# Blocked FFN: weight buffers reassigned among the seven products and the opening of the product pipeline reordered on ACT and DVE

A Trainium2 kernel in raw Bass, reviewed for correctness before it was run.

## The reference

~~~python
import math
import jax, jax.numpy as jnp
from jax import lax
import numpy as np
D_MODEL = 1024
BATCH = 1
SEQ = 512
DEPTH = 2
N_MIXERS = 2
EPS = 1e-6
POOL_WINDOWS = (2, 4, 8, 16)
N_POOL_GROUPS = len(POOL_WINDOWS)
POOL_GROUP_DIM = D_MODEL // N_POOL_GROUPS
HEAD_DIM = 64
N_HEADS = D_MODEL // HEAD_DIM
D_ATTN = N_HEADS * HEAD_DIM
ATTN_PATTERNS = ((128, 1), (512, 4), (2048, 16))
N_ATTN_GROUPS = len(ATTN_PATTERNS)
HEAD_GROUPS = tuple(N_HEADS // N_ATTN_GROUPS + (1 if g < N_HEADS % N_ATTN_GROUPS else 0) for g in range(N_ATTN_GROUPS))
ROPE_THETA = 10000.0
D_FF = -(-8 * D_MODEL // (3 * 256)) * 256
N_POOL_LAYERS = (DEPTH + 1) // 2
N_ATTN_LAYERS = DEPTH // 2
NEG_INF = -1e30
def rmsnorm(x, g):
    xf = x.astype(jnp.float32)
    y = xf * lax.rsqrt(jnp.mean(xf * xf, axis=-1, keepdims=True) + EPS)
    return (y * g.astype(jnp.float32)).astype(x.dtype)
def rope(t):
    S, hd = t.shape[1], t.shape[-1]
    inv_freq = 1.0 / (ROPE_THETA ** (jnp.arange(0, hd, 2, dtype=jnp.float32) / hd))
    ang = jnp.arange(S, dtype=jnp.float32)[:, None] * inv_freq[None, :]
    ang = jnp.concatenate([ang, ang], axis=-1)[None, :, None, :]
    tf = t.astype(jnp.float32)
    t1, t2 = tf[..., : hd // 2], tf[..., hd // 2 :]
    rot = jnp.concatenate([-t2, t1], axis=-1)
    return (tf * jnp.cos(ang) + rot * jnp.sin(ang)).astype(t.dtype)
def pool_mixer(h, w_in, w_group, scale, w_out):
    B, S, _ = h.shape
    u = jnp.einsum('bsd,de->bse', h, w_in).reshape(B, S, N_POOL_GROUPS, POOL_GROUP_DIM)
    cs = jnp.cumsum(u.astype(jnp.float32), axis=1)
    pos = jnp.arange(S)
    outs = []
    for g, w in enumerate(POOL_WINDOWS):
        c = cs[:, :, g]
        lag = jnp.pad(c, ((0, 0), (w, 0), (0, 0)))[:, :S]
        cnt = jnp.minimum(pos + 1, w).astype(jnp.float32)[None, :, None]
        outs.append((c - lag) / cnt - u[:, :, g].astype(jnp.float32))
    p = jnp.stack(outs, axis=2).astype(h.dtype)
    z = jnp.einsum('bsgc,gce->bsge', p, w_group).reshape(B, S, D_MODEL) * scale
    return jnp.einsum('bsd,de->bse', z, w_out)
def dilated_window_attention(q, k, v, window, dilation):
    B, S, H, hd = q.shape
    w = window // dilation
    L = S // dilation
    nb = -(-L // w)
    Lp = nb * w
    def to_blocks(t):
        t = t.reshape(B, L, dilation, H, hd)
        t = jnp.pad(t, ((0, 0), (0, Lp - L), (0, 0), (0, 0), (0, 0)))
        return t.reshape(B, nb, w, dilation, H, hd)
    qb, kb, vb = to_blocks(q), to_blocks(k), to_blocks(v)
    def with_prev(t):
        prev = jnp.concatenate([jnp.zeros_like(t[:, :1]), t[:, :-1]], axis=1)
        return jnp.concatenate([prev, t], axis=2)
    kc, vc = with_prev(kb), with_prev(vb)
    s = jnp.einsum('bnqrhd,bnkrhd->bnrhqk', qb, kc).astype(jnp.float32)
    qi = jnp.arange(w)[:, None]
    kj = jnp.arange(2 * w)[None, :]
    dist = w + qi - kj
    key_idx = jnp.arange(nb)[:, None, None] * w - w + kj[None]
    mask = (dist >= 0)[None] & (dist <= w)[None] & (key_idx >= 0)
    s = jnp.where(mask[None, :, None, None], s, NEG_INF)
    m = jnp.max(s, axis=-1, keepdims=True)
    e = jnp.exp(s - m)
    den = jnp.sum(e, axis=-1, keepdims=True)
    p = (e / den).astype(v.dtype)
    o = jnp.einsum('bnrhqk,bnkrhd->bnqrhd', p, vc)
    lse = (m + jnp.log(den))[..., 0]
    lse = jnp.transpose(lse, (0, 1, 4, 2, 3))
    o = o.reshape(B, Lp, dilation, H, hd)[:, :L].reshape(B, S, H, hd)
    lse = lse.reshape(B, Lp, dilation, H)[:, :L].reshape(B, S, H)
    return o, lse
def attn_mixer(h, w_qkv, w_out):
    B, S, _ = h.shape
    qkv = jnp.einsum('bsd,de->bse', h, w_qkv).reshape(B, S, 3, N_HEADS, HEAD_DIM)
    q = rope(qkv[:, :, 0]) * jnp.asarray(HEAD_DIM ** -0.5, dtype=h.dtype)
    k = rope(qkv[:, :, 1])
    v = qkv[:, :, 2]
    outs, lses = [], []
    start = 0
    for (window, dilation), n_g in zip(ATTN_PATTERNS, HEAD_GROUPS):
        sl = slice(start, start + n_g)
        o_g, lse_g = dilated_window_attention(q[:, :, sl], k[:, :, sl], v[:, :, sl], window, dilation)
        outs.append(o_g)
        lses.append(jax.nn.logsumexp(lse_g, axis=-1) - math.log(n_g))
        start += n_g
    alpha = jax.nn.softmax(jnp.stack(lses, axis=-1), axis=-1)
    merged = jnp.concatenate(
        [o_g * (N_ATTN_GROUPS * alpha[:, :, g]).astype(o_g.dtype)[:, :, None, None] for g, o_g in enumerate(outs)],
        axis=2,
    ).reshape(B, S, D_ATTN)
    return jnp.einsum('bse,ed->bsd', merged, w_out)
def swiglu(h, w_gate, w_up, w_down):
    g = jnp.einsum('bsd,df->bsf', h, w_gate)
    u = jnp.einsum('bsd,df->bsf', h, w_up)
    return jnp.einsum('bsf,fd->bsd', jax.nn.silu(g) * u, w_down)
def first_inputs(seed: int = 0) -> dict:
    key = jax.random.key(seed)
    ks = jax.random.split(key, 14)
    f32 = jnp.float32
    nrm = lambda k, shape, fan_in: jax.random.normal(k, shape, f32) * (fan_in ** -0.5)
    return {
        "x": jax.random.normal(ks[0], (BATCH, SEQ, D_MODEL), f32),
        "norm_mix": 1.0 + 0.05 * jax.random.normal(ks[1], (DEPTH, D_MODEL), f32),
        "norm_ffn": 1.0 + 0.05 * jax.random.normal(ks[2], (DEPTH, D_MODEL), f32),
        "norm_final": 1.0 + 0.05 * jax.random.normal(ks[3], (D_MODEL,), f32),
        "pool_w_in": nrm(ks[4], (N_POOL_LAYERS, D_MODEL, D_MODEL), D_MODEL),
        "pool_w_group": nrm(ks[5], (N_POOL_LAYERS, N_POOL_GROUPS, POOL_GROUP_DIM, POOL_GROUP_DIM), POOL_GROUP_DIM),
        "pool_scale": 1.0 + 0.1 * jax.random.normal(ks[6], (N_POOL_LAYERS, D_MODEL), f32),
        "pool_w_out": nrm(ks[7], (N_POOL_LAYERS, D_MODEL, D_MODEL), D_MODEL),
        "attn_w_qkv": nrm(ks[8], (N_ATTN_LAYERS, D_MODEL, 3 * D_ATTN), D_MODEL),
        "attn_w_out": nrm(ks[9], (N_ATTN_LAYERS, D_ATTN, D_MODEL), D_ATTN),
        "ffn_w_gate": nrm(ks[10], (DEPTH, D_MODEL, D_FF), D_MODEL),
        "ffn_w_up": nrm(ks[11], (DEPTH, D_MODEL, D_FF), D_MODEL),
        "ffn_w_down": nrm(ks[12], (DEPTH, D_FF, D_MODEL), D_FF),
    }
def first_block(x, norm_mix, norm_ffn, norm_final, pool_w_in, pool_w_group, pool_scale, pool_w_out,
              attn_w_qkv, attn_w_out, ffn_w_gate, ffn_w_up, ffn_w_down):
    for i in range(DEPTH):
        h = rmsnorm(x, norm_mix[i])
        j = i // N_MIXERS
        if i % N_MIXERS == 0:
            y = pool_mixer(h, pool_w_in[j], pool_w_group[j], pool_scale[j], pool_w_out[j])
        else:
            y = attn_mixer(h, attn_w_qkv[j], attn_w_out[j])
        x = x + y
        h = rmsnorm(x, norm_ffn[i])
        x = x + swiglu(h, ffn_w_gate[i], ffn_w_up[i], ffn_w_down[i])
    return rmsnorm(x, norm_final)
MIX_WIDTH = D_MODEL
SGU_CHUNK = 128
SGU_WIDTH = MIX_WIDTH // 2
SGU_GROUPS = 4
SGU_GROUP_DIM = SGU_WIDTH // SGU_GROUPS
ATT_WIDTH = MIX_WIDTH - SGU_WIDTH
ATT_HEAD_DIM = 64
ATT_HEADS = ATT_WIDTH // ATT_HEAD_DIM
IDX_HEADS = 4
IDX_HEAD_DIM = 64
TOPK_MAX = 256
ROPE_THETA_2 = 500000.0
ROPE_FRACTION = 4
D_FF_2 = 2816
Q_BLOCK = 128
RMS_EPS = 1e-6
N_MOD = 9
OFF_SGU_U = 0
OFF_SGU_V = OFF_SGU_U + SGU_WIDTH
OFF_Q = OFF_SGU_V + SGU_WIDTH
OFF_K = OFF_Q + ATT_WIDTH
OFF_V = OFF_K + ATT_WIDTH
OFF_IQ = OFF_V + ATT_WIDTH
OFF_IK = OFF_IQ + IDX_HEADS * IDX_HEAD_DIM
OFF_IW = OFF_IK + IDX_HEAD_DIM
PROJ_WIDTH = OFF_IW + IDX_HEADS
def rms_norm(x, g):
    xf = x.astype(jnp.float32)
    y = xf * lax.rsqrt(jnp.mean(xf * xf, axis=-1, keepdims=True) + RMS_EPS)
    return (y * g.astype(jnp.float32)).astype(x.dtype)
def modulate(h, shift, scale):
    return h * (1 + scale[:, None, :]) + shift[:, None, :]
def swiglu_2(h, w_in, w_out):
    g, u = jnp.split(h @ w_in, 2, axis=-1)
    return (jax.nn.silu(g) * u) @ w_out
def rope_tables(positions, rot_dim):
    inv_freq = ROPE_THETA_2 ** (-jnp.arange(0, rot_dim, 2, dtype=jnp.float32) / rot_dim)
    ang = positions.astype(jnp.float32)[..., None] * inv_freq
    return jnp.cos(ang)[:, :, None, :], jnp.sin(ang)[:, :, None, :]
def partial_rope(x, cos, sin):
    half = cos.shape[-1]
    rot = 2 * half
    xr = x[..., :rot].astype(jnp.float32)
    x1, x2 = xr[..., :half], xr[..., half:]
    out = jnp.concatenate([x1 * cos - x2 * sin, x2 * cos + x1 * sin], axis=-1).astype(x.dtype)
    return jnp.concatenate([out, x[..., rot:]], axis=-1)
def chunked_sgu(u, v, w_s, b_s):
    B, S, _ = u.shape
    n_chunk = S // SGU_CHUNK
    v = v.reshape(B, n_chunk, SGU_CHUNK, SGU_GROUPS, SGU_GROUP_DIM)
    causal = jnp.tril(jnp.ones((SGU_CHUNK, SGU_CHUNK), dtype=bool))
    w = jnp.where(causal[None], w_s, 0).astype(v.dtype)
    mixed = jnp.einsum('gts,bnsgc->bntgc', w, v) + b_s.T[None, None, :, :, None].astype(v.dtype)
    return u * mixed.reshape(B, S, SGU_WIDTH)
def dsa_attention(q, k, v, qi, ki, wi):
    B, S = q.shape[0], q.shape[1]
    top_k = min(TOPK_MAX, S // 4)
    n_blk = S // Q_BLOCK
    def to_blocks(a):
        return a.reshape((B, n_blk, Q_BLOCK) + a.shape[2:]).swapaxes(0, 1)
    t_blocks = jnp.arange(S, dtype=jnp.int32).reshape(n_blk, Q_BLOCK)
    key_pos = jnp.arange(S, dtype=jnp.int32)
    ki_f = ki.astype(jnp.float32)
    scale = ATT_HEAD_DIM ** -0.5
    def one_block(args):
        qb, qib, wib, tb = args
        logits = jax.nn.relu(jnp.einsum('bqhd,bsd->bqhs', qib.astype(jnp.float32), ki_f))
        score = jnp.einsum('bqh,bqhs->bqs', wib.astype(jnp.float32), logits)
        causal = key_pos[None, :] <= tb[:, None]
        score = jnp.where(causal[None], score, -jnp.inf)
        _, idx = lax.top_k(score, top_k)
        valid = idx <= tb[None, :, None]
        kg = jax.vmap(lambda kb, ib: kb[ib])(k, idx)
        vg = jax.vmap(lambda vb, ib: vb[ib])(v, idx)
        s = jnp.einsum('bqhd,bqkhd->bhqk', qb, kg).astype(jnp.float32) * scale
        s = jnp.where(valid[:, None], s, -jnp.inf)
        p = jax.nn.softmax(s, axis=-1).astype(vg.dtype)
        return jnp.einsum('bhqk,bqkhd->bqhd', p, vg)
    out = lax.map(one_block, (to_blocks(q), to_blocks(qi), to_blocks(wi), t_blocks))
    return out.swapaxes(0, 1).reshape(B, S, ATT_WIDTH)
def token_mix(h, cos, sin, w_in, sgu_w, sgu_b, w_out):
    B, S, _ = h.shape
    p = h @ w_in
    u = jax.nn.gelu(p[..., OFF_SGU_U:OFF_SGU_V], approximate=False)
    va = jax.nn.gelu(p[..., OFF_SGU_V:OFF_Q], approximate=False)
    a_out = chunked_sgu(u, va, sgu_w, sgu_b)
    q = partial_rope(p[..., OFF_Q:OFF_K].reshape(B, S, ATT_HEADS, ATT_HEAD_DIM), cos, sin)
    k = partial_rope(p[..., OFF_K:OFF_V].reshape(B, S, ATT_HEADS, ATT_HEAD_DIM), cos, sin)
    v = p[..., OFF_V:OFF_IQ].reshape(B, S, ATT_HEADS, ATT_HEAD_DIM)
    qi = partial_rope(p[..., OFF_IQ:OFF_IK].reshape(B, S, IDX_HEADS, IDX_HEAD_DIM), cos, sin)
    ki = partial_rope(p[..., OFF_IK:OFF_IW][:, :, None, :], cos, sin)[:, :, 0, :]
    wi = p[..., OFF_IW:PROJ_WIDTH]
    b_out = dsa_attention(q, k, v, qi, ki, wi)
    return jnp.concatenate([a_out, b_out], axis=-1) @ w_out
def second_inputs(seed: int = 0) -> dict:
    key = jax.random.key(seed)
    ks = jax.random.split(key, 24)
    f32 = jnp.float32
    L, D = DEPTH, D_MODEL
    def nrm(k, shape, scale):
        return jax.random.normal(k, shape, f32) * scale
    x = jax.random.normal(ks[0], (BATCH, SEQ, D), f32)
    c = jax.random.normal(ks[1], (BATCH, D), f32)
    positions = (jnp.arange(SEQ, dtype=jnp.int32)[None, :]
                 + jax.random.randint(ks[2], (BATCH, 1), 0, 4096, dtype=jnp.int32))
    return {
        "x": x,
        "c": c,
        "positions": positions,
        "ada_w": nrm(ks[3], (L, D, N_MOD * D), 0.5 * D ** -0.5),
        "ada_b": nrm(ks[4], (L, N_MOD * D), 0.01),
        "norm_ffn1": 1.0 + nrm(ks[5], (L, D), 0.02),
        "ffn1_w_in": nrm(ks[6], (L, D, 2 * D_FF_2), D ** -0.5),
        "ffn1_w_out": nrm(ks[7], (L, D_FF_2, D), D_FF_2 ** -0.5),
        "norm_mix": 1.0 + nrm(ks[8], (L, D), 0.02),
        "mix_w_in": nrm(ks[9], (L, D, PROJ_WIDTH), D ** -0.5),
        "sgu_w": nrm(ks[10], (L, SGU_GROUPS, SGU_CHUNK, SGU_CHUNK), SGU_CHUNK ** -0.5),
        "sgu_b": 1.0 + nrm(ks[11], (L, SGU_GROUPS, SGU_CHUNK), 0.02),
        "mix_w_out": nrm(ks[12], (L, MIX_WIDTH, D), MIX_WIDTH ** -0.5),
        "norm_ffn2": 1.0 + nrm(ks[13], (L, D), 0.02),
        "ffn2_w_in": nrm(ks[14], (L, D, 2 * D_FF_2), D ** -0.5),
        "ffn2_w_out": nrm(ks[15], (L, D_FF_2, D), D_FF_2 ** -0.5),
        "final_norm": 1.0 + nrm(ks[16], (D,), 0.02),
    }
def second_block(x, c, positions, ada_w, ada_b, norm_ffn1, ffn1_w_in, ffn1_w_out,
              norm_mix, mix_w_in, sgu_w, sgu_b, mix_w_out,
              norm_ffn2, ffn2_w_in, ffn2_w_out, final_norm):
    cos, sin = rope_tables(positions, ATT_HEAD_DIM // ROPE_FRACTION)
    cos, sin = cos.astype(x.dtype), sin.astype(x.dtype)
    c_act = jax.nn.silu(c)
    for l in range(DEPTH):
        mod = c_act @ ada_w[l] + ada_b[l]
        sh1, sc1, g1, sh2, sc2, g2, sh3, sc3, g3 = jnp.split(mod, N_MOD, axis=-1)
        h = modulate(rms_norm(x, norm_ffn1[l]), sh1, sc1)
        x = x + 0.5 * g1[:, None, :] * swiglu_2(h, ffn1_w_in[l], ffn1_w_out[l])
        h = modulate(rms_norm(x, norm_mix[l]), sh2, sc2)
        x = x + g2[:, None, :] * token_mix(h, cos, sin, mix_w_in[l], sgu_w[l], sgu_b[l], mix_w_out[l])
        h = modulate(rms_norm(x, norm_ffn2[l]), sh3, sc3)
        x = x + 0.5 * g3[:, None, :] * swiglu_2(h, ffn2_w_in[l], ffn2_w_out[l])
    return rms_norm(x, final_norm)
def setup_inputs(seed=0):
    out = dict(first_inputs(seed))
    for name, value in second_inputs(seed + 1).items():
        if name != "x":
            out[name + "_2"] = value
    return out
def reference(
    x, norm_mix, norm_ffn, norm_final, pool_w_in, pool_w_group, pool_scale, pool_w_out,
    attn_w_qkv, attn_w_out, ffn_w_gate, ffn_w_up, ffn_w_down, c_2, positions_2, ada_w_2,
    ada_b_2, norm_ffn1_2, ffn1_w_in_2, ffn1_w_out_2, norm_mix_2, mix_w_in_2, sgu_w_2, sgu_b_2,
    mix_w_out_2, norm_ffn2_2, ffn2_w_in_2, ffn2_w_out_2, final_norm_2,
):
    x = first_block(
        x, norm_mix, norm_ffn, norm_final, pool_w_in, pool_w_group, pool_scale, pool_w_out,
        attn_w_qkv, attn_w_out, ffn_w_gate, ffn_w_up, ffn_w_down,
    )
    return second_block(
        x, c_2, positions_2, ada_w_2, ada_b_2, norm_ffn1_2, ffn1_w_in_2, ffn1_w_out_2,
        norm_mix_2, mix_w_in_2, sgu_w_2, sgu_b_2, mix_w_out_2, norm_ffn2_2, ffn2_w_in_2,
        ffn2_w_out_2, final_norm_2,
    )
_drawn_inputs = setup_inputs
def setup_inputs(seed=0):
    import zlib
    import numpy as np
    out = dict(_drawn_inputs(seed))
    spreads = {}
    factors = {'ada_b_2': 3.999,
     'norm_ffn1_2': 8.0,
     'norm_mix_2': 6.584,
     'sgu_b_2': 8.0,
     'norm_ffn2_2': 8.0,
     'final_norm_2': 2.73}
    for name, (base, spread) in spreads.items():
        noise = np.random.default_rng([zlib.crc32(name.encode()), seed]).standard_normal(out[name].shape)
        drawn = base * np.exp(spread * noise) if base else spread * noise
        out[name] = __import__('jax').numpy.asarray(drawn.astype(out[name].dtype))
    for name, factor in factors.items():
        out[name] = (out[name] * factor).astype(out[name].dtype)
    return out
~~~

## The kernel before

This version passed the check below.

Parts that the change does not touch are left out, as marked.

~~~python
from contextlib import ExitStack
import numpy as np
import concourse.bass as bass
from concourse import mybir
P = 128
S = 512
D = 1024
KC = D // P
NB = S // P
DFF = 2816
NF = DFF // P
HD = 64
EPS = 1e-6
NEG = -1e30
TAKEN = -3e38
SLAB = 1024
RAW = 4
SPL = 2
POOL_LO = (10, 23)
BLOCKED = (4, 5)
F32 = mybir.dt.float32
FR = mybir.dt.float32r
I32 = mybir.dt.int32
ACT = mybir.ActivationFunctionType
ALU = mybir.AluOpType
AX_X = mybir.AxisListType.X
POOL_WINDOWS = (2, 4, 8, 16)
HEAD_GROUPS = ((0, 6), (6, 11), (11, 16))
TOPK = 128
SGU_GROUPS = 4
IDX_HEADS = 4
N_MOD = 9
OFF_U, OFF_VA, OFF_Q, OFF_K, OFF_V, OFF_IQ, OFF_IK, OFF_IW = 0, 512, 1024, 1536, 2048, 2560, 2816, 2880
VEC_ROWS = {}
# ... lines 35 to 39 left out
N_VEC = _at
TRI = [64 * b * (b + 1) for b in range(NB + 1)]
def constants():
# ... lines 43 to 56 left out
    ang = np.tile(ang, (4, 1)).astype(np.float64)
# ... lines 58 to 91 left out
def program(nc, x, norm_mix, norm_ffn, norm_final, pool_w_in, pool_w_group, pool_scale, pool_w_out,
# ... lines 93 to 95 left out
    with ExitStack() as ctx:
        arena_at = (nc.sbuf_base + 31) // 32 * 32
        ctx.enter_context(nc.sbuf_tensor("arena", [P, 212480 // 4], F32))
        cursor = [arena_at]
        def place(name, shape, dt=F32, at=None):
            size = int(np.prod(shape[1:])) * 4
            if at is None:
                at = cursor[0]
# ... lines 104 to 136 left out
        REG_END = reg + 2 * NF * S * 4
# ... lines 138 to 147 left out
        T_AT = reg + NF * S * 4
# ... lines 149 to 151 left out
        s_tile = place("s_tile", [P, 4, 2, 4, S // 2], FR, at=T_AT + 3 * SLAB * 4)
        w_hi_more = place("w_hi_more", [P, 2, SLAB], FR, at=ada_at)
        w_lo_more = place("w_lo_more", [P, 2, SLAB], FR, at=ada_at + 2 * SLAB * 4)
        def layout(prefix, items):
            at, got = reg, {}
            for name, shape, dt in items:
                got[name] = place(prefix + name, shape, dt, at=at)
                at += (int(np.prod(shape[1:])) * (2 if dt == mybir.dt.bfloat16 else 4) + 31) // 32 * 32
            assert at <= REG_END, (prefix, at - REG_END)
            return got
# ... lines 162 to 170 left out
        BF = mybir.dt.bfloat16
# ... lines 172 to 194 left out
        SCORE_AT = reg + (16 + 4 + 6 + 4 + 4) * S * 4
# ... lines 196 to 204 left out
        UT_AT = reg + (16 + 4 + 6) * S * 4
# ... lines 206 to 210 left out
        bank = [ctx.enter_context(nc.psum_tensor(f"bank{i}", [P, S], F32)) for i in range(8)]
        def sem(name):
            return ctx.enter_context(nc.semaphore(name))
# ... lines 214 to 303 left out
        s_gain = sem("final_gain_loaded")
        s_wgt = sem("first_half_of_x_gained")
        s_ssq = sem("token_sum_of_squares_by_act")
        s_ynat2 = sem("y_first_half_scaled_by_act")
        s_t = sem("weight_block_sum_ready")
        s_evac = sem("product_copied_by_act")
        s_comb = sem("products_added")
        s_sil = sem("gate_activated")
        s_mul = sem("gate_times_up_ready")
        s_ssum = sem("h_block_sum_ready")
        s_shi = sem("h_block_sum_hi_ready")
        s_slo = sem("h_block_sum_lo_ready")
        def kview(w):
            return w.rearrange("(k p) c -> p k c", p=P)
        def pairs_of(w, col0, n_pairs):
            v = kview(w)
            return [v[:, 4 * half:4 * half + 4, col0 + 256 * j:col0 + 256 * j + 256]
                    for j in range(n_pairs) for half in range(2)]
        def down_slabs(w):
            v = kview(w)
            return [v[:, 2 * kk:2 * kk + 2, 512 * half:512 * half + 512] for half in range(2) for kk in range(NF // 2)]
        ROTATED = ("q", "k", "iq", "ik")
        A1_GROUPS = [(2, [(kind, 2 * j), (kind, 2 * j + 1)]) for kind in ("q", "k", "v") for j in range(4)]
        A2_GROUPS = [(2, [("iq", 0), ("iq", 1)]), (1, [("ik", 0)])]
        for kind in ("q", "k", "va", "u", "v"):
            A2_GROUPS += [(2, [(kind, 2 * j), (kind, 2 * j + 1)]) for j in range(2)]
        wg = pool_w_group[0].rearrange("g (k p) e -> p (g k) e", p=P)
        n_slabs, n_loads = 0, 0
        N0, R0 = {}, {}
        for name, n in [("pool_in", 8), ("group", 2), ("pool_out", 8), ("ffn0", 66), ("proj0", 24), ("out0", 8),
                        ("ffn1", 66), ("ffn2", 66), ("proj1", 23), ("out1", 8), ("ffn3", 66), ("ffn4", 66),
                        ("proj2", 23), ("out2", 8), ("ffn5", 66)]:
            N0[name], R0[name] = n_slabs, n_loads
            n_slabs += n + (30 if name in [f"ffn{f}" for f in BLOCKED] else 0)
            n_loads += n
        def load_of(n):
            return n - 30 * sum(n >= N0[f"ffn{f}"] + 74 for f in BLOCKED)
        def slab_of(r):
            return r + 30 * sum(r >= R0[f"ffn{f}"] + 44 for f in BLOCKED)
        def raw_slab(n):
            return raw[:, load_of(n) % RAW, :]
        PRODUCT_LOAD = {0: 0, 3: 2, 5: 3}
        PRODUCT_SUM = {1: 1, 2: 2, 4: 3, 6: 4}
        SLOT_BACK = (3, 3, 3, 7, 4, 4, 4)
        def product_slab(f, j):
            q = (0, 1, 2, 3, 0, 1, 2)[j]
            if q < 2:
                q = (N0[f"ffn{f}"] + q) % 2
                return w_hi[:, q, :], w_lo[:, q, :]
            return w_hi_more[:, q - 2, :], w_lo_more[:, q - 2, :]
        def order(f):
            return BLOCKED.index(f)
        gate_of = [ffn_w_gate[0], ffn_w_gate[1]] + [None] * 4
        up_of = [ffn_w_up[0], ffn_w_up[1]] + [None] * 4
        down_of = [ffn_w_down[0], ffn_w_down[1], ffn1_w_out_2[0], ffn2_w_out_2[0], ffn1_w_out_2[1], ffn2_w_out_2[1]]
        for f, w in ((2, ffn1_w_in_2[0]), (3, ffn2_w_in_2[0]), (4, ffn1_w_in_2[1]), (5, ffn2_w_in_2[1])):
            gate_of[f], up_of[f] = w[:, 0:DFF], w[:, DFF:2 * DFF]
        H0 = {name: 8 * i for i, name in enumerate(
            ["n0", "n1", "n2", "attn0", "n3", "n5", "n6", "attn1", "n7", "n8", "n9", "attn2", "n10"])}
        KEPT = [{2: "n5", 3: "n7", 4: "n8", 5: "n10"}[f] for f in BLOCKED]
        HT0 = {name: 8 * i for i, name in enumerate(["n5", "n6", "n7", "n8", "n9", "n10"])}
        SCALED_AFTER = {0: "n0", 1: "n1", 2: "n2", 3: "n3"}
        GAIN_ROW = {0: VEC_ROWS["norm_mix"], 1: VEC_ROWS["norm_ffn"], 2: VEC_ROWS["norm_mix"] + KC, 3: VEC_ROWS["norm_ffn"] + KC}
        X_BANKS = (2, 3, 4, 6)
        def nth(q):
            return q + 1 if q < 4 else q
        def sq_count(q, k):
            return 24 + 2 * k + q - 3 if q in (4, 5) else 8 * (q - 1) + k + 1
        def sum_count(q, k):
            return 7 * (q - 1) + k if q < 4 else (21 + 2 * (k - 1) + q - 3 if q < 6 else 6 * q - 3 + k)
        OT0 = [0, 8, 12]
        SPREAD_BANKS = (6, 7, 4, 5)
        ON0 = [0, 9, 17]
        OUT_BANK = {"pool_out": 4, "out0": 0, "out1": 0, "out2": 0}
        STEP_BANKS = (0, 1, 6, 7)
        MIX_BANKS = (0, 1, 6)
        TILE_U = 15
        SGU_AT = {20: (0, 1), 22: (2, 3)}
        ROUNDS = {12: 1, 13: 1, 14: 2, 15: 3, 16: 3, 17: 2, 18: 2, 19: 2}
        LAST_ROUNDS = {20: 1, 21: 5, 22: 2}
        MIX_ROUNDS = range(0, 8)
        assert sum(ROUNDS.values()) == TOPK // 8 == sum(LAST_ROUNDS.values()) + len(MIX_ROUNDS)
        V0 = [0, 8, 12]
        ACT0 = {"pool": 0} | {f: 8 + NF * f for f in range(6)}
        A0 = []
        for pair_at in range(0, HEAD_GROUPS[0][1], 2):
            for h in (pair_at, pair_at + 1):
                A0.append((h, 0, [(4 * h, 0, 0, 0, P, 0), (4 * h + 1, P, 0, P, 2 * P, P)]))
            for h in (pair_at, pair_at + 1):
                A0.append((h, 3, [(4 * h + 2, 2 * P, P, 0, 2 * P, P), (4 * h + 3, 3 * P, 2 * P, 2 * P, 2 * P, P)]))
        for g in (1, 2):
            for h in range(*HEAD_GROUPS[g]):
                A0.append((h, 0, [(4 * h + r, r * P, r * P, r * P, P, (2 + g) * P) for r in range(4)]))
        LAST_STEP = {h: s for s, (h, _, _) in enumerate(A0)}
        DONE_AT = {s: h for h, s in LAST_STEP.items()}
        V_EARLY = 6
        V_STEP = {12: 6, 15: 7}
        DILATED = HEAD_GROUPS[0][1]
        O_VECTOR = (6, 8, 10, 12)
        ATT = [dict(nh=16, u0=0, h0=0, nu=len(A0), b=a1), dict(nh=8, u0=len(A0), h0=16 - len(O_VECTOR), p0=16, nu=32, b=a2),
# ... lines 404 to 418 left out
        for name in N0:
            AT0[name], DT0[name] = a, d
            if name == "pool_in":
                a += 8
            elif name.startswith("ffn") and int(name[3:]) not in BLOCKED:
                a += NF
                d += NF
# ... lines 426 to 432 left out
        FILL_END = (range(at, at + 2), range(at + 2, 32))
        OUT_SPLIT = {u + 1: s // 8 + 2 for u in FILL for s in FILL[u] if s % 8 == 7 and s < 24}
        PART_AT = {u + 1: s // 4 for u in FILL for s in FILL[u] if s % 4 == 3}
        RING = []
# ... lines 437 to 440 left out
        RING_AT = {entry: i for i, entry in enumerate(RING)}
        def ring_bank(kind, n):
            return bank[2 + RING_AT[kind, n] % 2]
        INDEX_SLOTS = (7, 9, 11)
# ... lines 445 to 601 left out
        PHASE_LD = [64, 64 + 64, 64 + 128]
        @block.scalar
        def _(act):
            steps = [0]
            def link(ins):
                steps[0] += 1
                ins.then_inc(s_act, 1)
                act.wait_ge(s_act, steps[0])
            def split_hi(nb, i=0):
                if nb >= n_slabs:
                    return
# ... lines 613 to 662 left out
                else:
                    act.wait_ge(s_mean, nth(q) - 1)
                    nc.scalar.activation(sd4[:, 0, :], bank[7][:, 0:NB], ACT.Sqrt, bias=small[:, 65:66]).then_inc(s_sd, 1)
                if shift is not None and shift % 72 != 24:
                    silu_table()
                base = H0[hname]
                for k in range(KC):
                    act.wait_ge(s_htmp, HT0[hname] + k + 1)
                    src = h_f[:, k, :] if hname in KEPT else work[:, k % 4, :]
                    if shift is None:
                        nc.scalar.activation(h_hi[:, k, :], src, ACT.Copy).then_inc(s_hhi, 1)
                    else:
                        if k == 0:
                            act.wait_ge(s_mod, 18 if shift < 72 else 36)
                        nc.scalar.activation(h_hi[:, k, :], src, ACT.Identity,
                                             bias=mod[:, shift + k:shift + k + 1]).then_inc(s_hhi, 1)
            def residual_squares(q, ks):
                for k in ks:
                    square_chunk(q, k)
                    if q == 4:
                        square_chunk(5, k)
                    if q in SCALED_AFTER:
                        gained_hi(q, k)
            def act_his(f, kk):
                m = N0[f"ffn{f}"] + 4 + 63
                act.wait_ge(s_mul, 22 * order(f) + 2 * kk + 2)
                if kk < 3:
                    act.wait_ge(s_lo, m + (1, 4, 6)[kk] + 1)
                else:
                    for c in (2 * kk, 2 * kk + 1):
                        act.wait_ge(s_used, m + (1, 2, 4, 5)[(c - 6) // 4] + 1)
                for c in (2 * kk, 2 * kk + 1):
                    nc.scalar.activation(act_hi[:, c, :], act_f[:, c, :], ACT.Copy).then_inc(s_ahi, 1)
            def blocked_ffn(f):
                n, r, o = N0[f"ffn{f}"], R0[f"ffn{f}"], order(f)
                shift = {2: 0, 3: 48, 4: 72, 5: 120}[f]
                l, which = shift // 72, shift % 72 // 48
                def product_hi(p, j, i):
                    m = n + 4 + 7 * p + j
                    if j in PRODUCT_LOAD:
                        x = r + 4 + 4 * p + PRODUCT_LOAD[j]
                        act.wait_ge(s_load[x % RAW], 16 * (x // RAW + 1) + 32 * i)
                        src = raw[:, x % RAW, :]
                    else:
                        act.wait_ge(s_t, 40 * o + 4 * p + PRODUCT_SUM[j] + 8 * i)
                        src = t_sum[j][:]
                    if p == 0 and j < 2 and isinstance(i, int) and i == 0:
                        act.wait_ge(s_used, n + 2 + j + 1)
                    else:
                        act.wait_ge(s_used, m - SLOT_BACK[j] + 1 + 14 * i)
                    nc.scalar.activation(product_slab(f, j)[0], src, ACT.Copy).then_inc(s_hi, 1)
                def sum_hi(x):
                    act.wait_ge(s_ssum, 4 * o + x + 1)
                    if x > 1:
                        nc.scalar.activation(s_tile[:, x, 0], sum_f[:, x], ACT.Copy).then_inc(s_shi, 1)
                        return
                    for k in range(4):
                        add = shift_sums[:, l, which, k:k + 1] if x == 0 else mod[:, shift + 4 + k:shift + 5 + k]
                        nc.scalar.activation(s_tile[:, x, 0, k, :], sum_f[:, x, k, :], ACT.Identity, bias=add).then_inc(s_shi, 1)
                def body(p, i, last=False):
                    m, e, muls = n + 4 + 7 * p, 30 * o + 3 * p, 22 * o + 2 * (p + 1)
                    one = bank[(1 + p) % 2]
                    act.wait_ge(s_used, m + 1 + 14 * i)
                    act.wait_ge(s_mul, muls - 1 + 4 * i)
                    nc.scalar.activation(work[:, 0, :], one[:], ACT.Copy).then_inc(s_evac, 1)
                    product_hi(p, 3, i)
                    if last:
                        act_his(f, 0)
                    act.wait_ge(s_used, m + 2 + 14 * i)
                    act.wait_ge(s_mul, muls + 4 * i)
                    nc.scalar.activation(work[:, 1, :], bank[2][:], ACT.Copy).then_inc(s_evac, 1)
                    product_hi(p, 4, i)
                    act.wait_ge(s_used, m + 3 + 14 * i)
                    nc.scalar.activation(work[:, 2, :], one[:], ACT.Copy).then_inc(s_evac, 1)
                    product_hi(p, 5, i)
                    product_hi(p, 6, i)
                    act.wait_ge(s_comb, e + 1 + 6 * i)
                    nc.scalar.activation(work[:, 0, :], work[:, 0, :], ACT.Silu).then_inc(s_sil, 1)
                    if last:
                        act_his(f, 1)
                        split_hi(n + 74)
                        act_his(f, 2)
                        split_hi(n + 75)
                    else:
                        product_hi(p + 1, 0, i)
                        product_hi(p + 1, 1, i)
                    act.wait_ge(s_used, m + 7 + 14 * i)
                    nc.scalar.activation(work[:, 3, :], one[:], ACT.Silu).then_inc(s_sil, 1)
                    if not last:
                        product_hi(p + 1, 2, i)
                split_hi(n + 2)
                sum_hi(0)
                sum_hi(1)
                split_hi(n + 3)
                for c in range(2):
                    act.wait_ge(s_used, n + 2)
                    act.wait_ge(s_hlo, H0[{2: "n5", 3: "n7", 4: "n8", 5: "n10"}[f]] + KC)
                    nc.scalar.activation(work[:, c, :], bank[c][:], ACT.Silu).then_inc(s_sil, 1)
                sum_hi(2)
                sum_hi(3)
                for j in range(3):
                    product_hi(0, j, 0)
                with act.Fori(0, 4) as i:
                    body(0, i)
                    body(1, i)
                body(0, 4)
                body(1, 4, True)
            def ffn(f, q_next):
                nb, at, dt, aa = N0[f"ffn{f}"], AT0[f"ffn{f}"], DT0[f"ffn{f}"], ACT0[f]
                def body(i, first=False):
                    split_hi(nb + 2, i)
                    split_hi(nb + 3, i)
                    if first:
                        deviation(2 * f + 1)
                    for c in range(2):
                        if f < 2:
                            act.wait_ge(s_gate, NF * f + c + 1 + 2 * i)
                            nc.scalar.activation(work[:, c, :], work[:, c, :], ACT.Silu).then_inc(s_actT, 1)
                        else:
                            act.wait_ge(s_used, nb + 2 + 4 * i)
                            nc.scalar.activation(work[:, c, :], bank[c][:], ACT.Silu).then_inc(s_actT, 1)
                    split_hi(nb + 4, i)
                    split_hi(nb + 5, i)
                    for c in range(2):
                        act.wait_ge(s_dveT, dt + c + 1 + 2 * i)
                        nc.scalar.activation(act_hi[:, bass.ds(i * 2 + c, 1), :], work[:, 2 + c:3 + c, :], ACT.Copy).then_inc(s_ahi, 1)
                if f in BLOCKED:
                    blocked_ffn(f)
                    nb += 30
                else:
                    if f < 2:
                        body(0, True)
                    with act.Fori(1 if f < 2 else 0, NF // 2) as i:
                        body(i)
                for s in range(22):
                    if f in BLOCKED and s + 3 < NF // 2:
                        act_his(f, s + 3)
                    if s < 21:
                        split_hi(nb + 44 + s + 2)
                    if f in (2, 4) and s in (17, 19):
                        j = (s - 17) // 2
                        act.wait_ge(s_tab, f - 2 + j + 1)
                        nc.scalar.activation(side["cos"][:, j, :], side["cos"][:, j, :], ACT.Sin).then_inc(s_sin, 1)
                    if 12 <= s < 16 and q_next is not None:
                        residual_squares(q_next, (s - 12,))
                if q_next is None:
                    return
                if q_next not in SCALED_AFTER:
                    root_table()
                residual_squares(q_next, (4, 5, 6))
                split_hi(nb + 67)
                residual_squares(q_next, (7,))
            def out_phase(name, q_next):
                nb = N0[name]
                for j in range(4):
                    split_hi(nb + 2 * j + 2)
                    split_hi(nb + 2 * j + 3)
                    residual_squares(q_next, (2 * j, 2 * j + 1))
            def out_rest(name, q_next):
                nb = N0[name]
                root_table()
                split_hi(nb + 5)
                for j in range(4):
                    if j < 3:
                        split_hi(nb + 6 + j)
                    residual_squares(q_next, (2 * j,))
                    if j == 3:
                        split_hi(nb + 9)
                    residual_squares(q_next, (2 * j + 1,))
            def project(m, groups, bufs):
# ... lines 833 to 843 left out
                for g, (slabs, tiles) in enumerate(groups + [(0, [])]):
# ... lines 845 to 848 left out
                    for j in range(slabs):
# ... lines 850 to 852 left out
                        if slot < 23:
                            split_hi(n + 2 + j)
                        elif m == 0:
                            nc.scalar.activation(scratch1[:], small[:, 65:66], ACT.Exp)
# ... lines 857 to 926 left out
            def mix(m):
# ... lines 928 to 955 left out
                for u in range(nu):
# ... lines 957 to 966 left out
                    if u == 0:
                        split_hi(out + 1)
                    if u in OUT_SPLIT:
                        split_hi(out + OUT_SPLIT[u])
                    if u in (10, 18, 26):
                        repeat_coefs(u // 8 - 1)
# ... lines 973 to 978 left out
            def dilated_attention():
# ... lines 980 to 1006 left out
                for s in range(n_steps):
                    if s in V_STEP:
                        split_v(V_STEP[s])
                    if s == 9:
                        split_hi(N0["out0"] + 1)
                    act.wait_ge(s_masked, s + 1)
                    if s >= 2:
# ... lines 1014 to 1046 left out
            nb = N0["pool_in"]
            split_hi(nb)
            act.wait_ge(s_setup, 1)
            link(nc.scalar.activation(vec[:], bank[5][:, 0:N_VEC], ACT.Copy))
            for k in range(KC):
                gained_hi(0, k)
                if k == 1:
                    split_hi(nb + 1)
                if k in (2, 3, 4, 5):
                    token_squares(k - 2)
                if k == 5:
                    first_deviation()
            split_hi(nb + 2)
            link(nc.scalar.activation(adab[:], bank[5][:, P:P + 2 * N_MOD * KC], ACT.Copy))
            split_hi(nb + 3)
            nc.scalar.activation(cact[:], vec[:, VEC_ROWS["c"]:VEC_ROWS["c"] + KC], ACT.Silu).then_inc(s_vec, 1)
            for j in range(4):
                if j < 3:
                    split_hi(nb + 4 + 2 * j)
                for n, c in enumerate((6 - 2 * j, 7 - 2 * j)):
                    act.wait_ge(s_win, 2 * j + n + 1)
                    nc.scalar.activation(p_hi[:, c, :], pP[:, n, :], ACT.Copy).then_inc(s_phi, 1)
                if j < 3:
                    split_hi(nb + 5 + 2 * j)
            nb = N0["group"]
            for j in range(2):
                split_hi(nb + j + 2)
                for c in range(4 - 4 * j, 8 - 4 * j):
                    act.wait_ge(s_used, nb + j + 1)
# ... lines 1076 to 1117 left out
        def _(dve):
            steps = [0]
            V = nc.vector
# ... lines 1121 to 1189 left out
                    dve.wait_ge(s_ahi, ACT0[f] + c + 1)
                    V.tensor_tensor(act_lo[:, c, :], act_f[:, c, :], act_hi[:, c, :].bitcast(F32), ALU.subtract).then_inc(s_alo, 1)
            def blocked_ffn(f):
                n, r, o = N0[f"ffn{f}"], R0[f"ffn{f}"], order(f)
                shift = {2: 0, 3: 48, 4: 72, 5: 120}[f]
                l, which = shift // 72, shift % 72 // 48
                def loaded(p, x, i):
                    a = r + 4 + 4 * p + x
                    dve.wait_ge(s_load[a % RAW], 16 * (a // RAW + 1) + 32 * i)
                    return raw[:, a % RAW, :]
                def weight_sum(p, j, i):
                    t = 40 * o + 4 * p + 8 * i
                    if j == 1:
                        low, up = loaded(p, 0, i), loaded(p, 1, i)
                        ins = V.tensor_tensor(t_sum[1][:], up, low, ALU.subtract)
                    elif j == 2:
                        up = loaded(p, 3, i)
                        dve.wait_ge(s_t, t + 1)
                        ins = V.tensor_tensor(t_sum[2][:], up, t_sum[1][:], ALU.subtract)
                    elif j == 4:
                        up, low = loaded(p, 3, i), loaded(p, 1, i)
                        ins = V.tensor_tensor(t_sum[4][:], up, low, ALU.subtract)
                    else:
                        up = loaded(p, 2, i)
                        dve.wait_ge(s_t, t + 2)
                        ins = V.tensor_tensor(t_sum[6][:], up, t_sum[2][:], ALU.subtract)
                    ins.then_inc(s_t, 1)
                def product_lo(p, j, i):
                    dve.wait_ge(s_hi, n + 4 + 7 * p + j + 1 + 14 * i)
                    src = raw[:, (r + 4 + 4 * p + PRODUCT_LOAD[j]) % RAW, :] if j in PRODUCT_LOAD else t_sum[j][:]
                    hi, lo = product_slab(f, j)
                    V.tensor_tensor(lo, src, hi.bitcast(F32), ALU.subtract).then_inc(s_lo, 1)
                def sum_lo(x):
                    if x > 1:
                        dve.wait_ge(s_shi, 10 * o + 8 + x - 1)
                        V.tensor_tensor(s_tile[:, x, 1], sum_f[:, x], s_tile[:, x, 0].bitcast(F32), ALU.subtract).then_inc(s_slo, 1)
                        return
                    for k in range(4):
                        dve.wait_ge(s_shi, 10 * o + 4 * x + k + 1)
                        add = shift_sums[:, l, which, k:k + 1] if x == 0 else mod[:, shift + 4 + k:shift + 5 + k]
                        V.scalar_tensor_tensor(out=s_tile[:, x, 1, k, :], in0=sum_f[:, x, k, :], scalar=add,
                                               in1=s_tile[:, x, 0, k, :].bitcast(F32), op0=ALU.add, op1=ALU.subtract).then_inc(s_slo, 1)
                def body(p, i, last=False):
                    m, e, b = n + 4 + 7 * p, 30 * o + 3 * p, p + 1
                    one = bank[(1 + p) % 2]
                    sil = 22 * o + 2 * b
                    def add(at, src, j, copied, nth_sum):
                        dve.wait_ge(s_evac, e + copied + 6 * i)
                        dve.wait_ge(s_used, m + j + 1 + 14 * i)
                        V.tensor_tensor(work[:, at, :], work[:, at, :], src[:], ALU.add).then_inc(s_comb, 1)
                    def times(at, other, half):
                        dve.wait_ge(s_sil, sil + half + 1 + 4 * i)
                        dve.wait_ge(s_comb, e + 3 + 6 * i)
                        V.tensor_tensor(act_f[:, bass.ds(i * 4 + 2 * b, 2), 256 * half:256 * half + 256],
                                        work[:, at, :].rearrange("p (c s) -> p c s", c=2),
                                        work[:, other, :].rearrange("p (c s) -> p c s", c=2), ALU.mult).then_inc(s_mul, 1)
                    product_lo(p, 3, i)
                    weight_sum(p, 6, i)
                    product_lo(p, 4, i)
                    if last:
                        act_los(f, 0)
                    product_lo(p, 5, i)
                    add(0, bank[3], 3, 1, 1)
                    product_lo(p, 6, i)
                    add(1, one, 4, 2, 2)
                    if last:
                        act_los(f, 1)
                        split_lo(n + 74)
                    else:
                        weight_sum(p + 1, 1, i)
                        product_lo(p + 1, 0, i)
                    add(2, bank[2], 5, 3, 3)
                    times(0, 2, 0)
                    if last:
                        act_los(f, 2)
                        split_lo(n + 75)
                    else:
                        product_lo(p + 1, 1, i)
                        weight_sum(p + 1, 2, i)
                        product_lo(p + 1, 2, i)
                        weight_sum(p + 1, 4, i)
                    times(3, 1, 1)
                def block(k0, q0):
                    return h_f[:, k0:k0 + 4, q0:q0 + 256]
                split_lo(n + 2)
                V.tensor_tensor(sum_f[:, 0], block(0, 256), block(4, 256), ALU.add).then_inc(s_ssum, 1)
                dve.wait_ge(s_ssum, 4 * o + 1)
                V.tensor_tensor(sum_f[:, 1], sum_f[:, 0], block(0, 0), ALU.subtract).then_inc(s_ssum, 1)
                split_lo(n + 3)
                V.tensor_tensor(sum_f[:, 2], block(0, 0), block(0, 256), ALU.subtract).then_inc(s_ssum, 1)
                dve.wait_ge(s_ssum, 4 * o + 2)
                V.tensor_tensor(sum_f[:, 3], block(4, 0), sum_f[:, 1], ALU.subtract).then_inc(s_ssum, 1)
                sum_lo(0)
                sum_lo(1)
                weight_sum(0, 1, 0)
                sum_lo(2)
                sum_lo(3)
                weight_sum(0, 2, 0)
                product_lo(0, 0, 0)
                for c in range(2):
                    dve.wait_ge(s_sil, 22 * o + c + 1)
                    dve.wait_ge(s_used, n + 4)
                    V.tensor_tensor(act_f[:, c, :], work[:, c, :], bank[2 + c][:], ALU.mult).then_inc(s_mul, 1)
                product_lo(0, 1, 0)
                product_lo(0, 2, 0)
                weight_sum(0, 4, 0)
                with dve.Fori(0, 4) as i:
                    body(0, i)
                    body(1, i)
                body(0, 4)
                body(1, 4, True)
            def ffn(f, q_next, gate):
                nb, at, dt, aa = N0[f"ffn{f}"], AT0[f"ffn{f}"], DT0[f"ffn{f}"], ACT0[f]
                late = 1 if f < 2 else 0
                done = N_MOD * f - late
                def ada_half(i, half):
                    dve.wait_ge(s_adaload[half], 16 * (done + 1) + 16 * i)
                    for j in range(4):
                        k = 4 * half + j
                        if k:
                            dve.wait_ge(s_adastep, 8 * done + k + 8 * i)
                        w = ada_w[:, half, j, :]
                        if k == 0:
                            ins = V.tensor_scalar(ada_acc[:], w, cact[:, 0:1], None, ALU.mult)
                        else:
                            ins = V.scalar_tensor_tensor(out=ada_acc[:], in0=w, scalar=cact[:, k:k + 1], in1=ada_acc[:],
                                                         op0=ALU.mult, op1=ALU.add)
                        ins.then_inc(s_adastep, 1)
                def body(i, ada, first=False):
                    split_lo(nb + 2, i)
                    if ada:
                        ada_half(i, 0)
                    split_lo(nb + 3, i)
                    if first:
                        rstd_columns(2 * f + 1)
                        dve.wait_ge(s_spread, 2 * f + 2)
                        V.tensor_copy(rstd_all[:], bank[6][:]).then_inc(s_wide, 1)
                        dve.wait_ge(s_wide, f + 1)
                    if f < 2:
                        for c in range(2):
                            dve.wait_ge(s_used, nb + 2 + 4 * i)
                            V.tensor_tensor(work[:, c, :], bank[c][:], rstd_all[:], ALU.mult).then_inc(s_gate, 1)
                    if ada:
                        ada_half(i, 1)
                    if ada:
                        dve.wait_ge(s_adastep, 8 * done + 8 + 8 * i)
                        V.transpose(ada_turned[:].rearrange("p b r -> p (b r)"), ada_acc[:]).then_inc(s_adaturn, 1)
                        dve.wait_ge(s_adaturn, done + 1 + i)
                        V.tensor_reduce(ada_cols[:], ada_turned[:], AX_X, ALU.add).then_inc(s_adacols, 1)
                    split_lo(nb + 4, i)
                    split_lo(nb + 5, i)
                    dve.wait_ge(s_alo, aa + 2 * i)
# ... lines 1342 to 1725 left out
            def out_rest(name, q_next, gate):
                nb, e = N0[name], 8 * (int(name[3:]) - 1) + 4
                split_lo(nb + 5)
                for j in range(4):
# ... lines 1730 to 1747 left out
            def dilated_attention():
# ... lines 1749 to 1772 left out
                F = bufs["fine"]
# ... lines 1774 to 1925 left out
        def _(pe):
            T = nc.tensor
# ... lines 1928 to 2015 left out
            def blocked_ffn(f, hname):
# ... lines 2017 to 2024 left out
                def product(p, j, i):
                    m, e, b = n + 4 + 7 * p + j, 30 * o + 3 * p, p + 1
                    one = bank[(1 + p) % 2]
                    dst = (one, bank[2], one, bank[3], one, bank[2], one)[j]
                    pe.wait_ge(s_lo, m + 1 + 14 * i)
                    if j == 0:
# ... lines 2031 to 2037 left out
                    else:
                        pe.wait_ge(s_evac, e + {2: 1, 5: 2, 4: 3}[j] + 6 * i)
                    if isinstance(i, int) and i == 0 and p == 0 and j in (1, 2, 4, 5):
                        pe.wait_ge(s_slo, 10 * o + {1: 4, 2: 8, 4: 9, 5: 10}[j])
                    hi, lo = (t.rearrange("p (k c) -> p k c", c=256) for t in product_slab(f, j))
# ... lines 2043 to 2065 left out
            def ffn(f, hname):
# ... lines 2067 to 2069 left out
                def body(i, ada, first=False):
# ... lines 2071 to 2088 left out
                    if ada:
                        pe.wait_ge(s_adacols, done + 1 + i)
                        if f or not isinstance(i, int):
                            pe.wait_ge(s_mod, done + i)
                        T.matmul(bank[5][:, 0:S // 32], quarter_sum[:], ada_cols[:], start=True, stop=True).then_inc(s_adamm, 1)
# ... lines 2094 to 2517 left out
_INS = ['x', 'norm_mix', 'norm_ffn', 'norm_final', 'pool_w_in', 'pool_w_group', 'pool_scale', 'pool_w_out',
# ... lines 2519 to 2521 left out
_CONSTS = ['squares', 'rope', 'masks', 'small']
def kernel(**inputs):
# ... lines 2524 to 2530 left out
    for name in _INS + _CONSTS:
        a = _np.ascontiguousarray(inputs[name] if name in inputs else consts[name])
        arrays[f"in_{name}_dram"] = a
        args.append(nc.dram_tensor(f"in_{name}_dram", a.shape, _mybir.dt.from_np(a.dtype), kind="ExternalInput").ap())
    out = nc.dram_tensor("out_0_dram", (1, S, D), F32, kind="ExternalOutput").ap()
# ... lines 2536 to 2539 left out
~~~

## The change

The two blocked feed-forward layers compute most gate and up tiles with seven block products per pair, after one ordinary pair of tiles. The change gives products 0, 1, 4 and 5 the extra buffers `w_hi_more`/`w_lo_more`, and products 2, 3 and 6 the regular `w_hi`/`w_lo` slots. The first two products then need not wait for the ordinary slabs to leave their slots. ACT and DVE use this freedom to prepare the first products between the last ordinary splits and the activation block sums, so that PE has less to wait for at the start of the products.

~~~diff
--- before.py
+++ after.py
@@ -346,12 +346,12 @@
         PRODUCT_SUM = {1: 1, 2: 2, 4: 3, 6: 4}
         SLOT_BACK = (3, 3, 3, 7, 4, 4, 4)
         def product_slab(f, j):
             q = (0, 1, 2, 3, 0, 1, 2)[j]
-            if q < 2:
-                q = (N0[f"ffn{f}"] + q) % 2
+            if q > 1:
+                q = (N0[f"ffn{f}"] + 3 - q) % 2
                 return w_hi[:, q, :], w_lo[:, q, :]
-            return w_hi_more[:, q - 2, :], w_lo_more[:, q - 2, :]
+            return w_hi_more[:, q, :], w_lo_more[:, q, :]
         def order(f):
             return BLOCKED.index(f)
         gate_of = [ffn_w_gate[0], ffn_w_gate[1]] + [None] * 4
         up_of = [ffn_w_up[0], ffn_w_up[1]] + [None] * 4
@@ -705,10 +705,11 @@
                         src = raw[:, x % RAW, :]
                     else:
                         act.wait_ge(s_t, 40 * o + 4 * p + PRODUCT_SUM[j] + 8 * i)
                         src = t_sum[j][:]
-                    if p == 0 and j < 2 and isinstance(i, int) and i == 0:
-                        act.wait_ge(s_used, n + 2 + j + 1)
+                    if p == 0 and j < 3 and isinstance(i, int) and i == 0:
+                        if j == 2:
+                            act.wait_ge(s_used, n + 4)
                     else:
                         act.wait_ge(s_used, m - SLOT_BACK[j] + 1 + 14 * i)
                     nc.scalar.activation(product_slab(f, j)[0], src, ACT.Copy).then_inc(s_hi, 1)
                 def sum_hi(x):
@@ -750,19 +751,20 @@
                     nc.scalar.activation(work[:, 3, :], one[:], ACT.Silu).then_inc(s_sil, 1)
                     if not last:
                         product_hi(p + 1, 2, i)
                 split_hi(n + 2)
+                product_hi(0, 0, 0)
                 sum_hi(0)
+                split_hi(n + 3)
                 sum_hi(1)
-                split_hi(n + 3)
+                product_hi(0, 1, 0)
                 for c in range(2):
                     act.wait_ge(s_used, n + 2)
                     act.wait_ge(s_hlo, H0[{2: "n5", 3: "n7", 4: "n8", 5: "n10"}[f]] + KC)
                     nc.scalar.activation(work[:, c, :], bank[c][:], ACT.Silu).then_inc(s_sil, 1)
                 sum_hi(2)
+                product_hi(0, 2, 0)
                 sum_hi(3)
-                for j in range(3):
-                    product_hi(0, j, 0)
                 with act.Fori(0, 4) as i:
                     body(0, i)
                     body(1, i)
                 body(0, 4)
@@ -1232,9 +1234,9 @@
                 def body(p, i, last=False):
                     m, e, b = n + 4 + 7 * p, 30 * o + 3 * p, p + 1
                     one = bank[(1 + p) % 2]
                     sil = 22 * o + 2 * b
-                    def add(at, src, j, copied, nth_sum):
+                    def add(at, src, j, copied):
                         dve.wait_ge(s_evac, e + copied + 6 * i)
                         dve.wait_ge(s_used, m + j + 1 + 14 * i)
                         V.tensor_tensor(work[:, at, :], work[:, at, :], src[:], ALU.add).then_inc(s_comb, 1)
                     def times(at, other, half):
@@ -1248,18 +1250,18 @@
                     product_lo(p, 4, i)
                     if last:
                         act_los(f, 0)
                     product_lo(p, 5, i)
-                    add(0, bank[3], 3, 1, 1)
+                    add(0, bank[3], 3, 1)
                     product_lo(p, 6, i)
-                    add(1, one, 4, 2, 2)
+                    add(1, one, 4, 2)
                     if last:
                         act_los(f, 1)
                         split_lo(n + 74)
                     else:
                         weight_sum(p + 1, 1, i)
                         product_lo(p + 1, 0, i)
-                    add(2, bank[2], 5, 3, 3)
+                    add(2, bank[2], 5, 3)
                     times(0, 2, 0)
                     if last:
                         act_los(f, 2)
                         split_lo(n + 75)
@@ -1274,26 +1276,26 @@
                 split_lo(n + 2)
                 V.tensor_tensor(sum_f[:, 0], block(0, 256), block(4, 256), ALU.add).then_inc(s_ssum, 1)
                 dve.wait_ge(s_ssum, 4 * o + 1)
                 V.tensor_tensor(sum_f[:, 1], sum_f[:, 0], block(0, 0), ALU.subtract).then_inc(s_ssum, 1)
+                product_lo(0, 0, 0)
                 split_lo(n + 3)
+                weight_sum(0, 1, 0)
+                sum_lo(0)
                 V.tensor_tensor(sum_f[:, 2], block(0, 0), block(0, 256), ALU.subtract).then_inc(s_ssum, 1)
+                product_lo(0, 1, 0)
                 dve.wait_ge(s_ssum, 4 * o + 2)
                 V.tensor_tensor(sum_f[:, 3], block(4, 0), sum_f[:, 1], ALU.subtract).then_inc(s_ssum, 1)
-                sum_lo(0)
                 sum_lo(1)
-                weight_sum(0, 1, 0)
-                sum_lo(2)
-                sum_lo(3)
                 weight_sum(0, 2, 0)
-                product_lo(0, 0, 0)
                 for c in range(2):
                     dve.wait_ge(s_sil, 22 * o + c + 1)
                     dve.wait_ge(s_used, n + 4)
                     V.tensor_tensor(act_f[:, c, :], work[:, c, :], bank[2 + c][:], ALU.mult).then_inc(s_mul, 1)
-                product_lo(0, 1, 0)
+                weight_sum(0, 4, 0)
                 product_lo(0, 2, 0)
-                weight_sum(0, 4, 0)
+                sum_lo(2)
+                sum_lo(3)
                 with dve.Fori(0, 4) as i:
                     body(0, i)
                     body(1, i)
                 body(0, 4)
~~~

## The check

The check is the build for the chip, then a run in the instruction-level simulator with its race detector on. The run must end, and the outputs must be finite and agree with the reference within bounds. The ways it can end:

A. it passes
B. a data race: two accesses to the same memory (SBUF, PSUM or DRAM) that nothing orders, a PSUM bank conflict among them
C. a semaphore race: a wait that different increments can meet, or an increment or clear that is not ordered with a wait and can change what the wait sees
D. deadlock or hang: instructions wait on each other for ever, whether the build finds the cycle, the simulator stops, or the run times out
E. NaN or inf turns up in an output or on the way
F. wrong values: finite, but they differ from the reference by more than the check allows
G. a read of memory that was never written or still holds another tile's data, or an access out of bounds
H. the build refuses the kernel: no space, an operand or instruction that the hardware rules do not allow, or a check of the builder such as low-precision accumulation
I. the chip stops the program with an error

## The review, before the run

Write n for `N0[f"ffn{f}"]`. Slabs n to n+3 are the ordinary pair, and product j of pair p is slab n+4+7p+j. `s_hi`, `s_lo` and `s_used` are running counts that stand for slab numbers, so each engine has to finish slabs in numerical order.

**Slot reuse.** Products 0/4 share more[0], 1/5 share more[1], and 2/6 share regular slot (n+1)%2. Product 3 has slot n%2 to itself. The distances to the previous user are 3, 3, 3, 7, 4, 4, 4, which equals `SLOT_BACK`.
- First product 2 replaces slab n+3 and waits `s_used` n+4. Safe.
- First product 3 replaces slab n+2, but its own wait is only n+1. The wait at the top of `body`, `act.wait_ge(s_used, m + 1 + 14 * i)`, already requires n+5. Safe.
- Down slabs n+74 and n+75 replace n+70 and n+73. If `split_hi` keeps the usual two-slot wait, these are covered.
- Products 0 and 1 have no slot wait. The extra buffers lie over the ada weights, and ACT's earlier `s_mod` wait of 36 covers those. For f=5, the preceding `split_hi(n + 2)` follows PE's work in this FFN. Safe.

**Block sums.** `s_ssum`, `s_shi`, `s_slo` and `s_t` still advance in the old order (sums 0–3, weight sums 1, 2, 4). `sum_lo(2)` and `sum_lo(3)` now run after `act_f[:, 0:2]` is written. That matters only if sums 2 or 3 lie under those two chunks, which is unlikely. `s_tile` and the three `t_sum` slabs exactly fill the half that starts at T_AT.

**Hang.** DVE's first product needs `s_hi` n+5. ACT reaches it through sum 0, which DVE has already issued, and `s_used` n+2, which needs only old slabs. Product 1 needs weight sum 1, and product 2 needs `s_used` n+4 and weight sum 2. No cycle is visible.

**s_hi.** ACT now issues `split_hi(n + 2)`, `product_hi(0, 0, 0)`, `split_hi(n + 3)`, so the count reads n+3, n+4, n+5. Value n+4 no longer means that slab n+3 is split. DVE survives this: `product_lo(0, 0, 0)` waits n+5 and runs before `split_lo(n + 3)`, so both high parts exist.

**s_lo: least trust.** DVE issues `split_lo(n + 2)`, `product_lo(0, 0, 0)`, `split_lo(n + 3)`. The count reads:
- n+3 after slab n+2;
- n+4 after product 0, which is slab n+4 in `w_lo_more[:, 0]`;
- n+5 after slab n+3, in `w_lo[:, (n+3)%2]`.

PE still takes slabs in numerical order, and the change does not touch PE. Its visible convention is `pe.wait_ge(s_lo, m + 1 + 14 * i)`, slab number plus one. For slab n+3 that is n+4, which product 0 now satisfies. PE may then read `w_lo[:, (n+3)%2]` while `split_lo(n + 3)` has yet to write it. Nothing else visible orders that write before the read. DVE's multiply waits `s_used` n+4, which is the opposite direction.

In time PE is probably still busy with slab n+2, about two dozen 512-column matmuls against one or two DVE instructions. The values may therefore come out right, but the race detector looks at ordering.

**Raw buffers.** The same count probably frees the load buffers. Load r+7 reuses `raw[(r+3) % RAW]`, and a release at `s_lo` n+4 would let the DMA overwrite the slab that `split_lo(n + 3)` still reads. Load r+8 reuses r+4's buffer. In `body`, `weight_sum(p + 1, 1, i)` precedes `product_lo(p + 1, 0, i)`, but the new opening reverses the two. A release keyed to product 0's low part alone would miss weight sum 1's read. The queue code is not shown, so these are secondary.

**Why not C.** In the blocked layers, only in-order DVE instructions appear to raise `s_lo`. The fault is that a count stands for the wrong slab, not that rival increments compete.

**Numerics and build.** Arithmetic, shapes and dtypes are unchanged. Dropping `nth_sum`, an unused argument, is harmless.

Chances: A 9%, B 80%, C 3%, D 3%, E 1%, F 2%, G 1%, H 1%, I 0%.

Forecast: B.

## The result

The version failed with a data race.

~~~text
RaceCondition: Single-core race (core 0)
WRITE(raw_52) without proper synchronization with prior op READ(raw_52) which is DVE instruction #2030, but this WRITE is only synchronized with DVE instructions through #2029. The current op is SDMA packets on HWDGE queue of SP (qSPDynamicHW) engines 0,1,2,3,4,5,6,7,8,9,10,11,12,13,14,15 (#362 on engine 0).
Prior Instruction I-7243 : DVE TensorTensor wait:S[slab_hi_ready]>=349 out=[dt.float32r@w_lo_54_set:[[2048, 128], [1, 1024]]] in=[dt.float32@raw_52_set:[[4096, 128], [1, 1024]], dt.float32@w_hi_53_set:[[2048, 128], [1, 1024]]] op=AluOpType.subtract  update:S[slab_lo_ready]++1
Current Instruction I-666 :  SP DMACopy wait:S[slab_lo_ready]>=349 out=[dt.float32@raw_52_set:[[4096, 128], [256, 4], [1, 256]]] in=[dt.float32@in_ffn1_w_in_2_dram_set+8653824:[[5632, 128], [720896, 4], [1, 256]]] queue=qSPDynamicHW mode=Copy oob_is_err=True cce_op=AluOpType.bypass single_packet=False ant_dge_precooked=True  update:S[slab_loaded_slot0]+=16
~~~

## The repair

A later version passed the same check. Against the failing version:

~~~diff
--- before.py
+++ after.py
@@ -746,21 +746,21 @@
                         split_hi(n + 75)
                     else:
                         product_hi(p + 1, 0, i)
                         product_hi(p + 1, 1, i)
                     act.wait_ge(s_used, m + 7 + 14 * i)
                     nc.scalar.activation(work[:, 3, :], one[:], ACT.Silu).then_inc(s_sil, 1)
                     if not last:
                         product_hi(p + 1, 2, i)
                 split_hi(n + 2)
+                split_hi(n + 3)
                 product_hi(0, 0, 0)
                 sum_hi(0)
-                split_hi(n + 3)
                 sum_hi(1)
                 product_hi(0, 1, 0)
                 for c in range(2):
                     act.wait_ge(s_used, n + 2)
                     act.wait_ge(s_hlo, H0[{2: "n5", 3: "n7", 4: "n8", 5: "n10"}[f]] + KC)
                     nc.scalar.activation(work[:, c, :], bank[c][:], ACT.Silu).then_inc(s_sil, 1)
                 sum_hi(2)
                 product_hi(0, 2, 0)
                 sum_hi(3)
@@ -1271,21 +1271,21 @@
                         product_lo(p + 1, 2, i)
                         weight_sum(p + 1, 4, i)
                     times(3, 1, 1)
                 def block(k0, q0):
                     return h_f[:, k0:k0 + 4, q0:q0 + 256]
                 split_lo(n + 2)
                 V.tensor_tensor(sum_f[:, 0], block(0, 256), block(4, 256), ALU.add).then_inc(s_ssum, 1)
                 dve.wait_ge(s_ssum, 4 * o + 1)
                 V.tensor_tensor(sum_f[:, 1], sum_f[:, 0], block(0, 0), ALU.subtract).then_inc(s_ssum, 1)
-                product_lo(0, 0, 0)
                 split_lo(n + 3)
                 weight_sum(0, 1, 0)
+                product_lo(0, 0, 0)
                 sum_lo(0)
                 V.tensor_tensor(sum_f[:, 2], block(0, 0), block(0, 256), ALU.subtract).then_inc(s_ssum, 1)
                 product_lo(0, 1, 0)
                 dve.wait_ge(s_ssum, 4 * o + 2)
                 V.tensor_tensor(sum_f[:, 3], block(4, 0), sum_f[:, 1], ALU.subtract).then_inc(s_ssum, 1)
                 sum_lo(1)
                 weight_sum(0, 2, 0)
                 for c in range(2):
                     dve.wait_ge(s_sil, 22 * o + c + 1)
~~~

## Which parts matter

Each of these was run through the same check:

- only the part of the repair at lines 755 to 757 (from `product_hi(0, 0, 0)`) of the failing version: failed with a data race, as before
- only the part of the repair at lines 1280 to 1283 (from `product_lo(0, 0, 0)`) of the failing version: failed with a data race ("RaceCondition: Single-core race (core 0) / WRITE(w_lo_54) without proper synchronization with prior op READ(w_lo_54) which is PE instruction #9727, but this WRITE is only synchronized with PE instructions through #9725. / Prior Instruction I-15880 :  PE Matmult out=[dt.float32@bank0_set:[[512, 128], [1, 512]]] in=[dt.float32r@h_hi_50_set+2560:[[4096, 128], [1, 512]], dt.float32r@w_lo_54_set+256:[[2048, 128], [1, 128]]] start_tensor_calc=False stop_tensor_calc=False tile_size=(128, 128) tile_position=(0, 0) ")

## Why

**Which instructions.** Adding the slab counts before `ffn4` gives 8+2+8+66+24+8+66+66+23+8+66 = 345. No blocked layer comes earlier, so `R0` is 345 too, and n = r = 345. The DMA's source offset 8653824 is 1024·5632 + 512·5632 + 2816 + 256. That is layer 1 of `ffn1_w_in_2`, the lower half of the rows, and the up columns from 256. It is load r+7 = 352, whose buffer is `raw[352 % 4]`, slot 0, as `slab_loaded_slot0` says. Slot 0 last held load 348, slab n+3.

DVE #2030 reads `raw` slot 0, writes `w_lo` slot 0 = (n+3)%2 and waits for a high count of 349 = n+4. That is `split_lo(n + 3)`. `product_lo(0, 0, 0)` waits n+5 = 350 and reads load 349 in slot 1, so it is not this instruction. Directly before `split_lo(n + 3)` in DVE order, it fits #2029.

**The fault.** `s_hi` and `s_lo` are running counts, and their waiters treat the value as slab number plus one. The changed DVE opening runs `split_lo(n + 2)`, `product_lo(0, 0, 0)`, `split_lo(n + 3)`. So `s_lo` reaches:
- 348 after slab 347;
- 349 after product 0, which is slab 349;
- 350 after slab 348.

SP's load 352 waits for 349, which used to mean that slab 348 had been split. Now product 0 meets that wait. SP is then ordered after DVE only through #2029, while #2030 may still be reading the buffer.

ACT made the same swap on `s_hi`: `split_hi(n + 2)`, `product_hi(0, 0, 0)`, `split_hi(n + 3)`.

**The repair.** Both hunks put slab n+3 before product 0. Each is needed, as the partial runs show:
- ACT lines alone: `s_lo` stays out of order, and the run fails as before.
- DVE lines alone: `split_lo(n + 3)` waits `s_hi` 349, which `product_hi(0, 0, 0)` now meets without an `s_used` wait of its own. The write to `w_lo` slot 0 is then no longer ordered after PE's reads of the slot's previous slab. The tool reports such a write against a matmul that reads `w_lo_54_set+256`, which fits slab n+1 = 346, k = 5, `bank0`.

Together they restore the meaning of both counts. This is a cure, because the existing waits again name the data they protect.

The reassignment in `product_slab`, the dropped slot waits of products 0 and 1, the removal of `nth_sum` and the other moved sums all remain in the repaired version. They are not the cause.

**Not settled.**
- The DVE hunk also moves `weight_sum(0, 1, 0)` ahead of `product_lo(0, 0, 0)`. That matters if load r+8 is released by product 0's low part. No run separates the two moves.
- PE probably also had an unordered read of `w_lo` slot 0 in the failing version, through the same value 349. The reported race is the DMA's, so no run shows it.
- The distance between #9725 and #9727 is not worked out.

## On a chip

It could do harm, because SP's wait would be met early in the same way and load 352 could overwrite `raw` slot 0 before `split_lo(n + 3)` has read all of it, giving a wrong low part. The Trainium skill, "DMA: Bandwidth & Descriptors", gives a first byte of about 0.6 µs from the SP queue, and its page "VectorE: DVE Perf Modes" gives an fp32 `tensor_tensor` of 1024 elements about (1024+151)/0.96 ≈ 1.2 µs, so the two can overlap. Whether they do depends on when SP reaches that wait, which no run above shows.

## The review in hindsight

The forecast and the mechanism were right. The deciding step was to write out the `s_lo` count in DVE order and see that "n+4 after product 0" had taken the place of slab n+3, while waiters still use slab number plus one.

The pair that the tool reported is in the review almost word for word: "a release at `s_lo` n+4 would let the DMA overwrite the slab that `split_lo(n + 3)` still reads." The review ranked it below PE's read of `w_lo`, because the queue code is left out. Nothing above shows the PE case firing.

It also saw the swapped `s_hi` count and said that DVE survives it, because `product_lo(0, 0, 0)` waits n+5 before `split_lo(n + 3)` runs. The run with only the DVE lines repaired is consistent with that: once DVE splits slab n+3 first, the remaining ACT swap fails by itself.

The doubt about `weight_sum(0, 1, 0)` is neither confirmed nor refuted. The repair moves that line back in front of product 0.

## What to carry to other kernels

When one running semaphore stands for "item k is done", moving a producer past another leaves the total right but gives at least one value a new meaning. After such a reorder, list the count after each increment and look up every waiter on each changed value: the next consumer, the buffer's refill DMA and the other engines. If a chain of engines passes the same numbering along, check every producer and every waiter in the chain. Here ACT and DVE were reordered alike and the kernel still raced, because SP's wait kept the old numbering; and the repair of either engine alone still raced.
